# A change to a kernel

A Trainium2 kernel in raw Bass. Each change is traced through the code before it is run; then its result is given, and at the end why.

## The inputs

From the reference program:

~~~python
D_MODEL = 2048
BATCH = 1
SEQ = 256
DEPTH = 2
N_A_LAYERS = DEPTH // 2
N_B_LAYERS = DEPTH - N_A_LAYERS
SSM_WIDTH = D_MODEL // 2
SSM_GROUP = 16
SSM_GROUPS = SSM_WIDTH // SSM_GROUP
SSM_STATE = 64
DT_MIN = 0.001
DT_MAX = 0.1
N_HEADS = 16
HEAD_DIM = 128
N_KV_HEADS = 4
HEADS_PER_KV = N_HEADS // N_KV_HEADS
ATTN_WIDTH = N_HEADS * HEAD_DIM
KV_WIDTH = N_KV_HEADS * HEAD_DIM
N_BRANCH = 3
CMP_BLOCK = 32
CMP_STRIDE = 16
SEL_BLOCK = 64
N_SELECT = 16
WINDOW = 512
Q_BLOCK = 64
B_IN_WIDTH = ATTN_WIDTH * (1 + N_BRANCH) + N_BRANCH * N_HEADS
LN_EPS = 1e-5
DEEPNORM_ALPHA = (2 * DEPTH) ** 0.25
DEEPNORM_BETA = (8 * DEPTH) ** -0.25
MASK_VALUE = -1e30
FORCE_SCORE = 1e6
N_RET_HEADS = D_MODEL // (2 * HEAD_DIM)
N_NA_HEADS = D_MODEL // (2 * HEAD_DIM)
N_DIFF_HEADS = D_MODEL // (2 * HEAD_DIM)
N_X_HEADS = 4
X_HEAD_DIM = 128
N_MEM = 256
GRID_W = 64
NA_WIN_ROWS = 8
NA_WIN_COLS = 16
RET_CHUNK = 128
ATTN_BLOCK = 128
FFN_HIDDEN = -((-8 * D_MODEL) // (3 * 256)) * 256
def setup_inputs(seed=0):
    out = dict(first_inputs(seed))
    for name, value in second_inputs(seed + 1).items():
        if name != "x":
            out[name + "_2"] = value
    return out
def setup_inputs(seed=0):
    import zlib
    import numpy as np
    out = dict(_drawn_inputs(seed))
    spreads = {}
    factors = {'a_lam_re': 64.0,
     'a_lam_im': 48.056,
     'a_log_dt': 50.376,
     'a_b_re': 64.0,
     'a_b_im': 64.0,
     'a_c_re': 64.0,
     'a_c_im': 64.0,
     'a_b_glu': 8.0,
     'cmp_pos_k': 8.0,
     'cmp_pos_v': 8.0,
     'norm_xattn_g_2': 8.0,
     'norm_mem_g_2': 8.0,
     'norm_ffn_g_2': 2.766,
     'ret_out_g_2': 5.851,
     'na_q_g_2': 8.0,
     'na_k_g_2': 8.0,
     'na_rpb_2': 3.428,
     'diff_q_g_2': 7.781,
     'diff_k_g_2': 5.177,
     'lambda_k2_2': 3.317,
     'diff_out_g_2': 5.717,
     'xq_g_2': 8.0,
     'xk_g_2': 8.0}
    for name, (base, spread) in spreads.items():
        noise = np.random.default_rng([zlib.crc32(name.encode()), seed]).standard_normal(out[name].shape)
        drawn = base * np.exp(spread * noise) if base else spread * noise
        out[name] = jnp.asarray(drawn.astype(out[name].dtype))
    for name, factor in factors.items():
        out[name] = (out[name] * factor).astype(out[name].dtype)
    return out
~~~

## The kernel

This version passes the check below. Parts that the changes do not touch are left out, as marked.

~~~python
import math
from itertools import chain as join
from contextlib import ExitStack
import numpy as np
import concourse.bass as bass
from concourse import mybir
F32 = mybir.dt.float32
F32R = mybir.dt.float32r
ALU = mybir.AluOpType
ACT = mybir.ActivationFunctionType
AX_X = mybir.AxisListType.X
P = 128
D = 2048
T = 256
MT = T // P
FT = D // P
SLOTS = 4
SPLIT_SLOTS = 2
SLOT = 2048
HALF = SLOT // 2
COLS = 512
SSM_TILES = 8
# ... lines 23 to 25 left out
DH = 128
KVH = 4
# ... lines 28 to 31 left out
H8 = 8
GRID = 64
ROWS = T // GRID
WIN_R, WIN_C = 8, 16
RPB_R, RPB_C = 2 * WIN_R - 1, 2 * WIN_C - 1
XH = 4
# ... lines 38 to 40 left out
DEPTH = 2
# ... lines 42 to 46 left out
ROUND = 1.5 * 2.0 ** 23
# ... lines 48 to 52 left out
def alternate(steps, blocks=None, counts=()):
    for k, _ in enumerate(steps):
        for _ in range(counts[k] if k < len(counts) else 0):
# ... lines 56 to 62 left out
    def add(self, ins):
        ins.then_inc(self.sem, 1)
        self.n += 1
    def settle(self):
        self.eng.wait_ge(self.sem, self.n)
class Dense:
    def __init__(self, plan, src, kt, cols, blocks, chunks, style, iters=1, hidden=False, joined=False, order=None):
        self.src, self.kt, self.cols, self.blocks, self.style = src, kt, cols, blocks, style
        self.order = range(blocks) if order is None else order
        self.iters, self.body, self.hidden = iters, chunks // iters, hidden
        self.block0, self.chunk0 = plan["blocks"], plan["chunks"]
# ... lines 74 to 80 left out
    def pair(self, c):
        return (self.chunk0 + c) % 2
    def block(self, c, b):
        return self.block0 + c * self.blocks + b
    def blocks_before(self, i, c, b):
        return i * (self.body * self.blocks) + self.block(c, b)
    def lefts(self, i, c):
        return i * self.body + (self.joined0 + c + 1)
    def pair_uses(self, i, c):
        return i * (self.body // 2) + (self.chunk0 + c) // 2
class Loose:
    def __init__(self, plan, blocks):
        self.block0, self.blocks = plan["blocks"], blocks
        plan["blocks"] += blocks
def program(nc, a, out):
    ctx = ExitStack()
    with ctx:
        def sb(name, *shape, dt=F32):
            return ctx.enter_context(nc.sbuf_tensor(name, list(shape), dt))
        def ps(name, *shape):
            return ctx.enter_context(nc.psum_tensor(name, list(shape), F32))
        def sem(name):
            return ctx.enter_context(nc.semaphore(name))
        ring = sb("ring", P, SLOTS, SLOT)
        xtok = sb("xtok", P, MT, D)
# ... lines 106 to 114 left out
        with ExitStack() as over:
            over.enter_context(nc.sbuf_tensor("below_gates", [P, 10752], F32))
            gateH = over.enter_context(nc.sbuf_tensor("gateH", [P, FT, NGATE], F32R))
            gateL = over.enter_context(nc.sbuf_tensor("gateL", [P, FT, NGATE], F32R))
        with ExitStack() as over:
            over.enter_context(nc.sbuf_tensor("below_lows", [P, 8192], F32))
            outL = over.enter_context(nc.sbuf_tensor("outL", [P, FT, T], F32R))
        with ExitStack() as over:
            over.enter_context(nc.sbuf_tensor("below_gelu", [P, 10752], F32))
            geluL = over.enter_context(nc.sbuf_tensor("geluL", [P, 8, T], F32R))
        with ExitStack() as over:
            over.enter_context(nc.sbuf_tensor("below_heads", [P, 10752], F32))
# ... lines 127 to 129 left out
        mem_kT = sb("mem_kT", P, DEPTH, XH, T)
        mem_v = sb("mem_v", P, DEPTH, MT, XH * DH)
# ... lines 132 to 142 left out
        state_half = sb("state_half", P, 2)
        group_quarter = sb("group_quarter", P, 2, 4)
        group_half = sb("group_half", P, 2)
# ... lines 146 to 148 left out
        colsB = sb("colsB", P, P)
# ... lines 150 to 161 left out
        rpb_pad = sb("rpb_pad", H8 * RPB_R, P)
# ... lines 163 to 174 left out
        rpb_dram = nc.dram_tensor("rpb_scratch", [H8 * RPB_R, GRID * P], F32, kind="Internal").ap()
        acc = ps("acc", P, 4, 512)
# ... lines 177 to 179 left out
        turn_banks = [psA[:, 0, :], psA[:, 1, :], psB[:, :], psC[:, :]]
# ... lines 181 to 188 left out
        hs = area(10752, MT, D)
        rowsA, rowsB, rowsC = area(8192, P), area(8320, P), area(8448, P)
        uT, zT5, glT = (area(2048 * k, 8, T) for k in range(3))
# ... lines 192 to 224 left out
        G_MIX, G_X, G_MEM, G_FFN = 0, 32, 64, 96
        C_LNG, C_LNB = 64, 96
        landed = [sem(f"weights_landed_{s}") for s in range(SLOTS)]
        blocks_done, halves_done = sem("weight_blocks_done"), sem("weight_first_halves_done")
        drained = [sem(f"chunks_drained_{p}") for p in range(2)]
        left_out, silu_done = sem("left_halves_out"), sem("hidden_silu_done")
        up_summed = sem("up_halves_summed")
        x_landed = [sem(f"x_landed_{k}") for k in range(2)]
# ... lines 233 to 235 left out
        pad_landed, pad_stored, bias_landed = sem("pad_landed"), sem("pad_stored"), sem("bias_landed")
# ... lines 237 to 247 left out
        turned = sem("tiles_turned")
        turned_h, turned_l = sem("turned_tiles_high"), sem("turned_tiles_low")
        h_made, l_made = sem("weight_highs_made"), sem("weight_lows_made")
# ... lines 251 to 264 left out
        z_written, z_turned, z_copied = sem("s5_z_written"), sem("s5_z_turned"), sem("s5_z_copied")
# ... lines 266 to 285 left out
        plan = {"blocks": 0, "chunks": 0, "joined": 0}
# ... lines 287 to 289 left out
        def feat(w, first, tiles, iters=1, joined=True):
            at = columns(w, FT, P)
            chunks = tiles // 2
            body = chunks // iters
            return Dense(plan, lambda i, c, b: at(i * (2 * body) + (first + 2 * c + b)), FT, P, 2, chunks,
                         "feat", iters, joined=joined)
        def tok(w, first, chunks, blocks, iters=1, k0=0, hidden=False, order=None):
            at = columns(w, 4, COLS)
            body = chunks // iters
# ... lines 299 to 302 left out
        s5_z = feat(a["a_w_in"][0], 8, 8, 2, joined=False)
        kv_mem = [(feat(a["w_xkv_2"][l], 0, XH, joined=False), tok(a["w_xkv_2"][l], 1, 1, 4)) for l in range(DEPTH)]
        glu_at = columns(a["a_w_glu"][0], 8, 2 * P)
        s5_glu = Dense(plan, lambda i, c, b: glu_at(c), 8, 2 * P, 1, 4, "feat")
        s5_out = tok(a["a_w_out"][0], 0, 4, 2, 2)
        kv_cmp = [feat(a["kv_w"], 4 * k, KVH) for k in range(2)]
# ... lines 309 to 348 left out
        def attn(q, k, K, v, mode, bias=None, gate=None, halves=1, **more):
# ... lines 350 to 412 left out
        norm_do = [dict(x=dqT[:, 2 * h:2 * h + 2, :], h=h, wide=True, rows=False, group=dif[2 * h + 1]["group"],
                        squares=dif_squares[h], means=dif_means_at[h][:, 2 * h:2 * h + 2],
                        spread=dif_spread_at[h // 2][:, h % 2 * T:(h % 2 + 1) * T],
                        roots=dif_roots[:, 2 * h:2 * h + 2]) for h in range(H8)]
# ... lines 417 to 420 left out
        n = spreads = 0
        for part in (norm_mem, norm_ret, norm_na, norm_x[0], norm_c, norm_do, norm_x[1]):
            for u in part:
# ... lines 424 to 434 stand in the diff
        inputs_at = {id(s5_glu): (geluH, geluL), id(b_out): (hidH, headL), id(ab_out): (hidH, outL), id(c_out): (hidL, outL)}
        for _, xo_, parts_ in layers:
            inputs_at[id(xo_)] = (xoH, xoL)
            inputs_at.update({id(ffn_out_): (hidH, hidL) for _, ffn_out_ in parts_})
        TURN_LN = [TURN_LN1, TURN_MIX[0]]
        STATS_IN_DRAIN = [LN1, LN2, RMS_XA[0], RMS_FFN[0], RMS_MIX[1], RMS_XA[1], RMS_FFN[1]]
# ... lines 441 to 452 stand in the diff
        W1_BLOCKS = [ph.block0 + b for ph in cmp_w1 for b in range(ph.blocks)]
        def spans(u):
            if "causal" in u:
                return [(0, P, P), (1, T, T)]
            return [(m, m * T, u["K"]) for m in range(MT)]
        def await_chunks(eng, ph):
            for last in (ph.end - 2, ph.end - 1):
                eng.wait_ge(drained[last % 2], last // 2 + 1)
        def await_chunk(eng, ph, c):
            eng.wait_ge(drained[ph.pair(c)], (ph.chunk0 + c) // 2 + 1)
        def await_turn(eng, call):
            eng.wait_ge(turned_l, FT * (call + 1))
        def take_left(act, ph, i, c, dst):
            act.wait_ge(blocks_done, ph.blocks_before(i, c, ph.blocks))
            first = 2 * ph.pair(c)
            act.copy(dst, acc[:, first:first + 2, 0:T]).then_inc(left_out, 1)
        def add_right(dve, ph, i, c, dst, left):
            dve.wait_ge(left_out, ph.lefts(i, c))
            first = 2 * ph.pair(c)
# ... lines 472 to 474 left out
        def drain_chunk(eng, ph, i, c, fn):
            eng.wait_ge(blocks_done, ph.blocks_before(i, c, ph.blocks))
            first = 2 * ph.pair(c)
# ... lines 478 to 480 left out
            fn(i, c, src).then_inc(drained[ph.pair(c)], 1)
# ... lines 482 to 519 left out
        for k, name in enumerate(("norm_mix_g_2", "norm_xattn_g_2", "norm_mem_g_2", "norm_ffn_g_2")):
            rows.append((rowsB[32 * k:32 * k + 32, :], a[name].rearrange("l (j p) -> (l j) p", p=P)))
        assert len(rows) == N_CONST
        ACT_ROWS = 17
        block = ctx.enter_context(nc.Block())
        @block.sync
# ... lines 526 to 533 stand in the diff
                if ph is not None:
                    dst = dst.rearrange("p (t n) -> p t n", t=ph)
                sp.dma_start(dst, src).then_inc(landed[slot], 16)
            def stream(ph):
                for i in range(ph.iters):
                    for c in range(ph.body):
                        for b in range(ph.blocks):
                            n = ph.block(c, b)
                            fetch(ph.src(i, c, b), ph.kt, n % SLOTS, ph.blocks_before(i, c, b), n)
# ... lines 543 to 547 left out
            for k in range(2):
                cols = slice(k * D // 2, (k + 1) * D // 2)
                sp.dma_start(xtok[:, :, cols], a["x"][0, :, cols].rearrange("(m p) d -> p m d", p=P))\
                    .then_inc(x_landed[k], 16)
                fetch(at.src(0, 0, k), at.kt, k, k, k)
            for dst, src in rows[ACT_ROWS:]:
                sp.dma_start(dst, src).then_inc(consts_landed, 16)
            for n in range(2, SLOTS):
                fetch(at.src(0, n // 2, n % 2), at.kt, n, n, n)
            sp.dma_start(hs, a["mem_2"][0].rearrange("(m p) d -> p m d", p=P)).then_inc(mem_landed, 16)
# ... lines 558 to 564 stand in the diff
                stream_w1(loose, a[name])
            for ph in kv:
                stream(ph)
            for hh in range(2):
                for ph in (b_q[hh], *b_z[hh]):
                    stream(ph)
# ... lines 571 to 583 left out
            await_chunks(sp, layers[1][2][-1][1])
            sp.dma_start(out[0].rearrange("(m p) d -> p m d", p=P), xtok[:, :, :]).then_inc(out_done, 16)
            sp.wait_ge(out_done, 16)
        @block.gpsimd
        def _(pool):
# ... lines 589 to 637 left out
            pool.wait_ge(x_landed[1], 16)
# ... lines 639 to 644 left out
            pool.dma_start(rpb_pad[:, GRID - WIN_C:GRID - WIN_C + RPB_C],
                           a["na_rpb_2"][0].rearrange("h r c -> (h r) c")).then_inc(pad_landed, 16)
            def widen(i):
                if i >= 1:
                    pool.wait_ge(z_turned, i)
                for h in range(2):
# ... lines 651 to 660 stand in the diff
                if q >= 2:
# ... lines 662 to 672 stand in the diff
            phase(0)
            pool.wait_ge(b_landed, 64)
            pool.tensor_scalar(c_raw[:, 1, :], c_raw[:, 1, :], -1.0, None, ALU.mult).then_inc(c_signed, 1)
            pool.wait_ge(c_signed, 1)
            pool.wait_ge(bbar_ready, 1)
# ... lines 678 to 690 stand in the diff
                                   a[name][l:l + 1, :].partition_broadcast(P).rearrange("p o d -> p (o d)"))\
                        .then_inc(ln_landed, 16)
            pool.wait_ge(act_l, split_steps(S_GLU + 1))
            chain.add(pool.memset(causal[:, :, :], 0.0))
# ... lines 695 to 712 left out
            pool.wait_ge(blocks_done, ab_rq.block0)
            load_ln(1)
            pool.wait_ge(pad_stored, 16)
            pool.wait_ge(ro_copied, H8)
            for r in range(ROWS):
                for h in range(H8):
# ... lines 719 to 723 left out
                    pool.dma_start(dst.rearrange("p (r c) -> p r c", c=GRID), src).then_inc(bias_landed, 16)
# ... lines 725 to 731 left out
        def _(pe):
# ... lines 733 to 735 left out
            def turn_steps(call, src, rms=None):
                for k in range(FT // 2):
                    if rms is not None and k % (FT // 4) == 0:
                        for m in range(MT):
                            pe.wait_ge(scaled[m], 2 * SCALED[rms] - 1 + k // (FT // 4))
                    if call == TURN_X and k % (FT // 4) == 0:
                        pe.wait_ge(x_landed[k // (FT // 4)], 16)
# ... lines 743 to 748 stand in the diff
                            ins = pe.transpose(bank[:, (f * MT + m) * P:(f * MT + m + 1) * P],
                                               src[:, m, (2 * k + f) * P:(2 * k + f + 1) * P], ident[:, :])
                    ins.then_inc(turned, 1)
                    if k % 2 == 1:
                        yield
            def turn_chunk(call, ph, i, c):
                j = i * ph.body + c
                pe.wait_ge(drained[ph.pair(c)], ph.pair_uses(i, c) + 1)
                for k in (2 * j, 2 * j + 1):
                    n = 8 * call + k
                    pe.wait_ge(turned_l, 2 * (n - turn_room(n) + 1))
# ... lines 760 to 764 left out
                    ins.then_inc(turned, 1)
            def turn_piece(call, k):
# ... lines 767 to 769 left out
                pe.wait_ge(turned_l, 2 * (n - turn_room(n) + 1))
# ... lines 771 to 775 left out
                ins.then_inc(turned, 1)
# ... lines 777 to 783 left out
            def late_chunk(call, ph):
                def late(t):
                    if t == LATE_TILE:
                        turn_chunk(call, ph, ph.iters - 1, ph.body - 1)
                return late
            def to_rows(dst, v):
                for j in range(v.shape[1]):
                    ins = pe.transpose(dst[:, j * P:(j + 1) * P], v[:, j:j + 1].to_broadcast([P, P]), ident[:, :])
                return ins
# ... lines 793 to 804 stand in the diff
                high, low = (w[:, s, :].rearrange("p (t n) -> p t n", t=ph.kt) for w in (wH, wL))
                if ph.style == "tok":
                    last_k = ph.blocks * ph.kt - 1
                    if i == 0 and c == 0 and splits:
                        pe.wait_ge(act_l, split_steps(splits[0]) + b + 1)
                    if i == 0 and c == 0 and ph.hidden:
                        pe.wait_ge(hid_l, hidden_before + ph.kt // 2 * (b + 1))
                    for t in range(ph.kt) if tiles is None else tiles:
                        k = b * ph.kt + t
                        if t == half:
                            pe.wait_ge(l_made, lows + 2)
                        if c == 0 and id(ph) in cross_units:
                            pe.wait_ge(o_used, cross_units[id(ph)][t]["group"] + 1)
# ... lines 818 to 822 left out
                        if t == half - 1:
                            ins.then_inc(halves_done, 1)
                    if tiles is not None and tiles[-1] != ph.kt - 1:
                        return
                elif ph.joined:
                    bank = pair[:, b, :]
                    for two in range(0, ph.kt, 2):
                        if two == half:
                            pe.wait_ge(l_made, lows + 2)
                        for t in (two, two + 1):
                            if late is not None:
                                late(t)
                            if turn_call is not None and i == 0 and c == 0 and b == 0:
                                pe.wait_ge(turned_l, FT * turn_call + t + 1)
# ... lines 837 to 841 left out
                        if two + 2 == half:
                            ins.then_inc(halves_done, 1)
                else:
                    for f in range(ph.cols // P):
                        dst = pair[:, 0, (b + f) * T:(b + f + 1) * T]
                        for t in range(ph.kt):
                            if f == 0 and t == half:
                                pe.wait_ge(l_made, lows + 2)
                            if turn_call is not None and i == 0 and c == 0 and b == 0:
                                pe.wait_ge(turned_l, FT * turn_call + t + 1)
                            for n, (x, w) in enumerate(((xH, high), (xL, high), (xH, low))):
                                ins = pe.matmul(dst, w[:, t, f * P:(f + 1) * P], x[:, t, :],
                                                start=t == 0 and n == 0,
                                                stop=t == ph.kt - 1 and n == 2)
                            if f == ph.cols // P - 1 and t == half - 1:
                                ins.then_inc(halves_done, 1)
                ins.then_inc(blocks_done, 1)
            def glu_half(c, k):
                ph = s5_glu
# ... lines 861 to 867 stand in the diff
                half = ph.kt // 2
                for f in range(ph.cols // P):
                    for t in range(half * k, half * (k + 1)):
                        for n, (x, w) in enumerate(((geluH, high), (geluL, high), (geluH, low))):
                            ins = pe.matmul(banks[:, f, :], w[:, t, f * P:(f + 1) * P], x[:, t, :],
                                            start=t == 0 and n == 0, stop=t == ph.kt - 1 and n == 2)
                ins.then_inc((halves_done, blocks_done)[k], 1)
# ... lines 875 to 895 left out
            def block_steps(ph, turn_call=None, late=None):
                for i in range(ph.iters):
                    for c in range(ph.body):
                        for b in range(ph.blocks):
                            one_block(ph, i, c, b, turn_call if i == 0 else None,
                                      late=late if i == c == b == 0 else None)
                            yield
# ... lines 903 to 988 left out
            def attend(part):
                for t in range(len(part) + 3):
# ... lines 991 to 1015 left out
                    if 0 <= t - 2 < len(part) and not part[t - 2]["held"]:
# ... lines 1017 to 1024 left out
                        for o in range(u["halves"]):
                            for kt in range(kts):
                                w = min(P, K - kt * P)
                                first = P if "causal" in u and kt == 1 else 0
# ... lines 1029 to 1041 left out
            u_blocks = block_steps(s5_u, TURN_X)
# ... lines 1043 to 1054 left out
            def s5_inputs(q):
                i, j = s5_pair(q)
                await_chunk(pe, s5_u, i // 2)
# ... lines 1058 to 1066 left out
            def s5_outputs(q):
                i, j = s5_pair(q)
                pe.wait_ge(h_ready, 4 * (q + 1))
                if i >= 2:
                    pe.wait_ge(y_summed, i - 1)
                for part in range(4):
                    for k in range(2):
                        rows_ = slice(32 * (j + k), 32 * (j + k + 1))
                        ins = pe.matmul(psC[rows_, (i % 2) * T:(i % 2 + 1) * T], turned_bc[i % 2][:, 2 + part // 2, rows_],
                                        s5_work[q % 2][part][:, k, :], start=part == 0, stop=part == 3)
                ins.then_inc(y_ready, 1)
            def s5_steps():
                for q in range(HALVES):
                    if q % 2 == 1 and (q + 1) // 2 < SSM_TILES:
                        s5_turn((q + 1) // 2)
                    yield
                    if q >= 1:
                        s5_outputs(q - 1)
# ... lines 1085 to 1102 stand in the diff
                glu_half(c, 1)
                glu_half(c + 1, 1)
            dense(s5_out, splits=[S_GLU])
            late = open_norm(TURN_LN1)
            alternate(head_means(norm_mem), join(block_steps(kv_cmp[0], TURN_LN1, late), block_steps(kv_cmp[1])),
                      MEM_FILL)
            for s, (ph, src) in enumerate(zip(cmp_w1, (kcT, vcT))):
                dense(kv_slc[s])
                await_chunks(pe, kv_cmp[s])
                pe.wait_ge(pos_ready, 2 * s + 2)
                for b in range(ph.blocks):
                    n = ph.block0 + b
                    pe.wait_ge(landed[n % SLOTS], 16 * (n // SLOTS + 1))
                    for j in range(16):
# ... lines 1117 to 1120 left out
                        if j == 7:
                            ins.then_inc(halves_done, 1)
                    ins.then_inc(blocks_done, 1)
# ... lines 1124 to 1262 left out
        def _(act):
# ... lines 1264 to 1271 left out
            def turn_steps(call, gain=None):
                for n in range(8 * call, 8 * call + 8):
                    act.wait_ge(turned, n + 1)
                    for f in range(2):
                        bank = turn_bank(n)[:, f * T:(f + 1) * T]
                        k = 2 * (n - 8 * call) + f
                        scale = 1.0 if gain is None else colsB[:, gain + k:gain + k + 1]
                        act.activation(actH[:, k, :], bank, ACT.Identity, scale=scale).then_inc(turned_h, 1)
                    if n % 2 == 1:
                        yield
            def norm_out(call, l):
                for n in range(8 * call, 8 * call + 8):
                    act.wait_ge(turned, n + 1)
                    k = 2 * (n - 8 * call)
                    for f in range(2):
                        at = 16 * l + k + f
                        act.activation(ln_out[:, n % 4, f, :], turn_bank(n)[:, f * T:(f + 1) * T], ACT.Identity,
                                       bias=colsC[:, C_LNB + at:C_LNB + at + 1],
                                       scale=colsC[:, C_LNG + at:C_LNG + at + 1]).then_inc(ln_filled, 1)
# ... lines 1291 to 1293 left out
            def split_piece(which, p):
                src, _, high, _ = SPLITS[which]
                act.activation(high[:, 4 * p:4 * p + 4, :], src[:, 4 * p:4 * p + 4, :], ACT.Identity).then_inc(act_h, 1)
# ... lines 1297 to 1303 left out
            def split_weights(slot, split_slot, number, landings, first, halves=(0, 1)):
                act.wait_ge(landed[slot], landings)
                for k in halves:
                    if first >= SPLIT_SLOTS:
                        act.wait_ge((halves_done, blocks_done)[k], number - (SPLIT_SLOTS - 1))
                    cols = slice(k * HALF, (k + 1) * HALF)
                    act.copy(wH[:, split_slot, cols], ring[:, slot, cols]).then_inc(h_made, 1)
            def split_at(n, halves=(0, 1)):
# ... lines 1312 to 1318 stand in the diff
                    take_left(act, ph, i, c, feat_slot(ph, fn, i, c))
                elif b == ph.blocks - 1 and fn is not None:
                    drain_chunk(act, ph, i, c, fn)
            def dense(ph, fn=None, ahead=0):
                for i in range(ph.iters):
                    for c in range(ph.body):
                        for b in range(ahead if i == c == 0 else 0, ph.blocks):
                            one_block(ph, i, c, b, fn)
            def block_steps(ph, fn=None, rms=None):
                for i in range(ph.iters):
                    for c in range(ph.body):
                        for b in range(ph.blocks):
                            one_block(ph, i, c, b, fn)
                            if rms is not None and i == c == 0 and b == 1:
                                row_factors(rms)
                            yield
# ... lines 1335 to 1346 left out
            def query_square(xq, u, c, turned_units):
                n = u["n"]
                await_chunk(act, xq, c)
# ... lines 1350 to 1357 left out
            def cross_exp(u):
# ... lines 1359 to 1361 left out
                for m in range(MT):
                    at = slice(m * T, (m + 1) * T)
                    act.activation(score[:, n % 2, at], psA[:, n % 2, at], ACT.Exp, bias=neg_max[:, n % 2, m:m + 1],
                                   scale=q_factor[:, MT * u["q_head"] + m:MT * u["q_head"] + m + 1],
# ... lines 1366 to 1477 left out
            def small_numbers():
# ... lines 1479 to 1507 left out
                for k in range(2):
                    cols = slice(k * D // 2, (k + 1) * D // 2)
# ... lines 1510 to 1520 left out
            u_blocks = u_steps()
            for _ in range(U_FIRST):
                next(u_blocks)
            def s5_trig(q):
                sin, cos = s5_sin[q % 2], s5_cos[q % 2]
                act.wait_ge(phase_ready, q + 1)
                act.activation(sin, cos, ACT.Sin, scale=TURN).then_inc(trig_ready, 1)
                chain.add(act.activation(cos, cos, ACT.Abs))
                chain.settle()
                act.activation(cos, cos, ACT.Sin, scale=-TURN, bias=consts[:, 2:3]).then_inc(trig_ready, 1)
# ... lines 1531 to 1533 left out
            def s5_gelu(k):
                act.wait_ge(y_summed, SSM_TILES // 2 * (k + 1))
                g = gT[:, 4 * k:4 * k + 4, :]
                act.activation(g, g, ACT.Gelu_apprx_tanh).then_inc(gelu_done, 1)
            def s5_steps():
                for q in range(HALVES):
# ... lines 1540 to 1545 left out
                    if q + 1 < HALVES:
                        s5_trig(q + 1)
            def mem_v_out(dst):
                return lambda i, c, src: act.activation(dst[:, :, :], src, ACT.Identity)
            def mem_keep(ph, dst):
                if ph.style == "feat":
# ... lines 1552 to 1562 stand in the diff
            alternate(s5_steps(), items, S5_FILL)
            next(items)
            act.wait_ge(gelu_done, 1)
            act.wait_ge(y_ready, HALVES - 1)
# ... lines 1567 to 1570 left out
            drain_chunk(act, kv_mem[1][1], 0, 0, mem_v_out(mem_v[:, 1]))
# ... lines 1572 to 1580 left out
            for c, _ in enumerate(block_steps(s5_glu, glu_gate)):
                if c == 2:
                    await_chunks(act, kv_mem[1][1])
# ... lines 1584 to 1789 left out
            items = dif_items()
# ... lines 1791 to 1795 left out
        def _(dve):
# ... lines 1797 to 1866 left out
            def turn_steps(call, gain=None):
                for n in range(8 * call, 8 * call + 8):
                    dve.wait_ge(turned_h, 2 * n + 2 - 16 * sum(call > at for at in TURN_LN))
                    for f in range(2):
                        bank = turn_bank(n)[:, f * T:(f + 1) * T]
                        k = 2 * (n - 8 * call) + f
                        scale = 1.0 if gain is None else colsB[:, gain + k:gain + k + 1]
                        dve.scalar_tensor_tensor(out=actL[:, k, :], in0=bank, scalar=scale,
                                                 in1=actH[:, k, :].bitcast(F32), op0=ALU.mult,
                                                 op1=ALU.subtract).then_inc(turned_l, 1)
                    if n % 2 == 1:
                        yield
# ... lines 1879 to 1884 left out
            def split(which):
                src, n, high, low = SPLITS[which]
                for k in range(0, n, 4):
                    dve.wait_ge(act_h, split_steps(which) + k // 4 + 1)
                    dve.tensor_tensor(low[:, k:k + 4, :], src[:, k:k + 4, :], high[:, k:k + 4, :].bitcast(F32),
                                      ALU.subtract).then_inc(act_l, 1)
# ... lines 1891 to 1897 stand in the diff
                dve.wait_ge(hroot_ready, u["n"] + 1)
                chain.add(dve.reciprocal(u["factor"], u["factor"]))
                chain.settle()
# ... lines 1901 to 1908 left out
            def cross_probs(u):
# ... lines 1910 to 1914 left out
                dve.tensor_tensor(s, s, f.unsqueeze(2).to_broadcast([P, MT, T]), ALU.mult).then_inc(probs_ready, 1)
# ... lines 1916 to 1920 left out
            def cross_attention(l, steps, last_stats):
# ... lines 1922 to 1938 left out
                by_row_factor(dst, add_right(dve, xq, 0, 1, dst, dst)).then_inc(drained[xq.pair(1)], 1)
# ... lines 1940 to 1945 left out
                cross_probs(u[3])
                split_weights_after(xo, 0, 0, 0)
                cross_low(l, u[2])
# ... lines 1949 to 1955 stand in the diff
                if rms is not None:
                    row_scale(rms)
                if b == ph.blocks - 1 and ph.joined:
                    dst = feat_slot(ph, fn, i, c)
                    ins = add_right(dve, ph, i, c, dst, dst)
                    if id(ph) in scaled_later:
# ... lines 1962 to 1964 left out
                    ins.then_inc(drained[ph.pair(c)], 1)
# ... lines 1966 to 1974 left out
            def block_steps(ph, fn=None, rms=None):
                for i in range(ph.iters):
                    for c in range(ph.body):
                        for b in range(ph.blocks):
                            one_block(ph, i, c, b, fn, rms=rms if i == c == 0 and b == 1 else None)
                            yield
# ... lines 1981 to 2093 left out
                def add(i, c, src):
                    x = xtok[:, :, bass.ts(i * ph.body + c, ph.cols)]
                    if ph.hidden:
                        for m in range(MT):
                            ins = dve.scalar_tensor_tensor(out=x[:, m, :], in0=src[:, m, :], scalar=rstd[:, m:m + 1],
                                                           in1=x[:, m, :], op0=ALU.mult, op1=ALU.add)
                        return ins
                    if factor_ == 1.0:
                        return dve.tensor_tensor(x, x, src, ALU.add)
                    return dve.scalar_tensor_tensor(out=x, in0=x, scalar=factor_, in1=src, op0=ALU.mult,
                                                    op1=ALU.add)
# ... lines 2105 to 2260 left out
            u_blocks = u_steps()
            for _ in range(U_FIRST):
                next(u_blocks)
            def s5_sum(i):
                dve.wait_ge(y_ready, 2 * i + 2)
                dve.scalar_tensor_tensor(out=gT[:, i, :], in0=uT[:, i, :], scalar=colsA[:, A_D + i:A_D + i + 1],
                                         in1=psC[:, (i % 2) * T:(i % 2 + 1) * T], op0=ALU.mult, op1=ALU.add)\
                    .then_inc(y_summed, 1)
            def s5_steps():
                for q in range(HALVES):
                    i, j0 = s5_pair(q)
                    sin, cos = s5_sin[q % 2], s5_cos[q % 2]
# ... lines 2273 to 2278 left out
                    dve.tensor_tensor(gr, bur, cos, ALU.mult).then_inc(bu_read, 1)
                    dve.tensor_tensor(t1, bui, sin, ALU.mult).then_inc(bu_read, 1)
                    dve.tensor_tensor(gi, bui, cos, ALU.mult).then_inc(bu_read, 1)
                    dve.tensor_tensor(t2, bur, sin, ALU.mult).then_inc(bu_read, 1)
# ... lines 2283 to 2291 left out
                    if q >= 2 and q % 2 == 0:
                        s5_sum(q // 2 - 1)
                    chain.settle()
                    dve.scalar_tensor_tensor(out=t2, in0=gi, scalar=-1.0, in1=sin, op0=ALU.mult, op1=ALU.mult)\
                        .then_inc(h_ready, 1)
                    dve.tensor_tensor(t1, gi, cos, ALU.mult).then_inc(h_ready, 1)
                    dve.wait_ge(h_ready, 4 * q + 2)
                    dve.tensor_tensor(gi, gr, sin, ALU.mult).then_inc(h_ready, 1)
# ... lines 2300 to 2312 stand in the diff
                await_chunk(dve, s5_glu, c)
                chain.add(dve.tensor_tensor(x, x, gT[:, 2 * c:2 * c + 2, :], ALU.mult))
                chain.settle()
                ins = dve.tensor_tensor(x, x, zT5[:, 2 * c:2 * c + 2, :], ALU.mult)
# ... lines 2317 to 2319 left out
                else:
                    ins.then_inc(glu_mixed, 1)
                if c == 2:
# ... lines 2323 to 2328 stand in the diff
            for s, x in enumerate((kcT, vcT)):
                dve.memset(x[:, KVH, BLOCK:T], 0.0).then_inc(pos_ready, 1)
                dve.tensor_copy(x[:, KVH, 0:BLOCK], colsC[:, BLOCK * s:BLOCK * (s + 1)]).then_inc(pos_ready, 1)
            alternate(head_norm(norm_mem), join(*(keep_steps(ph, dst) for ph, dst in zip(kv_cmp, (kcT, vcT)))),
                      MEM_FILL)
# ... lines 2334 to 2340 stand in the diff
                    next(rest)
            for s, ph in enumerate(cmp_w1):
                dve.wait_ge(blocks_done, ph.block0 + ph.blocks)
# ... lines 2344 to 2346 left out
            dve.tensor_tensor(gateL[:, :, :], gate_w, gateH[:, :, :].bitcast(F32), ALU.subtract).then_inc(gate_l, 1)
# ... lines 2348 to 2569 left out
            items = dif_items()
# ... lines 2571 to 2596 left out
~~~

## The check

Each version is built for the chip and then run in the instruction-level simulator with its race detector on. The run must end, and the outputs must be finite and agree with the reference within bounds. A version can fail by a data race, a semaphore race, a deadlock, NaN or inf, wrong values, a read of memory that it has not written, or a refusal by the build. The simulator fills memory that was never written with NaN and refuses most reads of bytes that still belong to an earlier tile. The race detector takes semaphore waits and drains, with what follows from them, as order. Queue order serves between TensorE's matmuls and transposes, except in the row-tile case below; on another engine it does not order a compute instruction's write after an earlier compute instruction's read, whatever the distance. It also counts as data races, when nothing orders them, two engines on one PSUM bank and 32-partition quadrant, reads included; two matmuls from different row tiles of one tiling mode into one bank and quadrant; and two Pool instructions in which different Q7 cores both read or both write the same 16 partitions, the cores being counted from each operand's start partition. A wait on an engine's compute instruction covers its earlier compute instructions. Most reads of SBUF or PSUM bytes last written under another tensor's name are refused, padding included.

## Change 1, to the kernel above

~~~diff
--- before.py
+++ after.py
@@ -424,11 +424,12 @@
                 u["n"], u["s"] = n, spreads
                 n += 1
                 spreads += not u["rows"]
-        TURN_X, TURN_MEM, TURN_LN1, TURN_MIX, TURN_XA, TURN_FFN = 0, (1, 2), 3, (4, 7), (5, 8), (6, 9)
+        TURN_X, TURN_MEM, TURN_LN1, TURN_MIX, TURN_XA, TURN_FFN = 0, 1, 2, (3, 6), (4, 7), (5, 8)
         RMS_MEM, LN1, LN2, RMS_MIX, RMS_XA, RMS_FFN = 0, 1, 2, (3, 6), (4, 7), (5, 8)
         SCALED = {RMS_MEM: 1}
         DEFERRED = [RMS_MIX[0], RMS_XA[0], RMS_FFN[0], RMS_MIX[1], RMS_XA[1], RMS_FFN[1]]
         LATE_TILE = FT // 2
+        FT_HALF = FT // 2
         scaled_later = {id(ph) for l in range(DEPTH) for ph in
                         (layers[l][0], *(x for pair in layers[l][2] for x in pair))} | {id(ph) for ph in (ab_rk, ab_rv, ab_nq, ab_nk, ab_nv, ab_rg, c_q, c_k, c_v)}
         cross_units = {id(layers[l][1]): xat[l] for l in range(DEPTH)}
@@ -441,12 +442,21 @@
         IN_FLIGHT = len(turn_banks)
         mem_banks = [acc[:, 1, :], acc[:, 3, :]]
         def turn_bank(n):
-            return mem_banks[n % 2] if n // 8 in TURN_MEM else turn_banks[n % IN_FLIGHT]
+            return mem_banks[n % 2] if n // 8 == TURN_MEM else turn_banks[n % IN_FLIGHT]
         def turn_room(n):
-            return len(mem_banks) if n // 8 in TURN_MEM else IN_FLIGHT
+            return len(mem_banks) if n // 8 == TURN_MEM else IN_FLIGHT
         HALVES = 2 * SSM_TILES
-        S5_FILL = [1, 1, 1, 2, 1, 1, 1, 2, 1, 1, 1, 2, 1, 1, 1, 2] + [1] * 13 + [0, 1, 0]
+        S5_FILL = [1] * 11 + [1, 1, 0] * 5 + [1, 1, 1] + [1, 1, 0]
         U_FIRST = 4
+        Z_TURNS = (2, 3, 4, 5)
+        UNSPLIT = [ph.block0 + b for pair in kv_mem for ph in pair for b in range(ph.blocks * ph.body)]
+        unsplit_layer = {id(ph): l for l, pair in enumerate(kv_mem) for ph in pair}
+        def split_before(n):
+            return n - sum(k < n for k in UNSPLIT)
+        def memT(l, t):
+            if l == 0:
+                return hs[:, t % 2, t // 2 * T:(t // 2 + 1) * T]
+            return xtok[:, t // FT_HALF, t % FT_HALF * T:(t % FT_HALF + 1) * T]
         MEM_FILL = [2, 2, 1, 1, 1, 1]
         def s5_pair(q):
             return q // 2, 2 * (q % 2)
@@ -526,8 +536,10 @@
         def _(sp):
             sp.dma_start(ldt2[64:96, :], a["a_log_dt"][0].rearrange("(j h) -> j h", h=2)).then_inc(ldt_landed, 16)
             def fetch(src, ph, slot, number, first):
-                if first >= SLOTS:
-                    sp.wait_ge(l_made, number * 2 - 2 * (SLOTS - 1))
+                if first - SLOTS in UNSPLIT:
+                    sp.wait_ge(blocks_done, first - SLOTS + 1)
+                elif first >= SLOTS:
+                    sp.wait_ge(l_made, 2 * split_before(number - SLOTS) + 2)
                 if first - SLOTS in W1_BLOCKS:
                     sp.wait_ge(blocks_done, first - SLOTS + 1)
                 dst = ring[:, slot, :]
@@ -558,7 +570,14 @@
             for n in range(SLOTS, 2 * SLOTS):
                 fetch(at.src(1, (n - SLOTS) // 2, n % 2), at.kt, n % SLOTS, n, n)
             stream(s5_z)
-            for ph in (*kv_mem[0], *kv_mem[1], s5_glu, s5_out, *kv_cmp):
+            for ph in (*kv_mem[0], *kv_mem[1], s5_glu):
+                stream(ph)
+            sp.wait_ge(blocks_done, s5_glu.block0)
+            for k in range(2):
+                cols = slice(k * D // 2, (k + 1) * D // 2)
+                sp.dma_start(xtok[:, :, cols], a["x"][0, :, cols].rearrange("(m p) d -> p m d", p=P))\
+                    .then_inc(x_landed[k], 16)
+            for ph in (s5_out, *kv_cmp):
                 stream(ph)
             for ph, loose, name in zip(kv_slc, cmp_w1, ("cmp_w1_k", "cmp_w1_v")):
                 stream(ph)
@@ -651,10 +670,10 @@
                     rows_b = wide_bc[:, 0:2, :].rearrange("p s (j h c) -> p s j h c", h=2, c=GROUP)[:, :, :, h, :]
                     pool.tensor_scalar(
                         rows_b, bbar[:, :, 4 * GROUP * i:4 * GROUP * (i + 1)].rearrange("p s (j c) -> p s j c", c=GROUP),
-                        state_half[:, h:h + 1], None, ALU.mult).then_inc(z_written, 1)
+                        state_half[:, h:h + 1], 1.0, ALU.mult, ALU.mult).then_inc(z_written, 1)
                     pool.tensor_scalar(
                         wide_bc[:, 2:4, STATES * h:STATES * (h + 1)], c_raw[:, :, STATES * i:STATES * (i + 1)],
-                        group_half[:, h:h + 1], None, ALU.mult).then_inc(z_written, 1)
+                        group_half[:, h:h + 1], 1.0, ALU.mult, ALU.mult).then_inc(z_written, 1)
             def phase(q):
                 i, j = s5_pair(q)
                 sin, cos = s5_sin[q % 2], s5_cos[q % 2]
@@ -662,11 +681,11 @@
                     pool.wait_ge(h_ready, 4 * (q - 1))
                 for k in range(2):
                     chain.add(pool.tensor_scalar(cos[:, k, :], time_row, ssm[:, 3, 4 * i + j + k:4 * i + j + k + 1],
-                                                 None, ALU.mult))
+                                                 0.0, ALU.mult, ALU.add))
                 chain.settle()
-                chain.add(pool.tensor_scalar(sin, cos, ROUND, None, ALU.add))
+                chain.add(pool.tensor_scalar(sin, cos, ROUND, 1.0, ALU.add, ALU.mult))
                 chain.settle()
-                chain.add(pool.tensor_scalar(sin, sin, ROUND, None, ALU.subtract))
+                chain.add(pool.tensor_scalar(sin, sin, -ROUND, 1.0, ALU.add, ALU.mult))
                 chain.settle()
                 pool.tensor_tensor(cos, cos, sin, ALU.subtract).then_inc(phase_ready, 1)
             pool.wait_ge(s5_frac0, 1)
@@ -678,13 +697,13 @@
             widen(0)
             phase(1)
             widen(1)
-            pool.wait_ge(pad_landed, 16)
-            pool.dma_start(rpb_dram.rearrange("n (p c) -> n p c", p=GRID),
-                           rpb_pad[:, :].unsqueeze(1).to_broadcast([H8 * RPB_R, GRID, P])).then_inc(pad_stored, 16)
             for q in range(2, HALVES):
                 phase(q)
                 if q % 2 == 1 and q < HALVES - 1:
                     widen((q + 1) // 2)
+            pool.wait_ge(pad_landed, 16)
+            pool.dma_start(rpb_dram.rearrange("n (p c) -> n p c", p=GRID),
+                           rpb_pad[:, :].unsqueeze(1).to_broadcast([H8 * RPB_R, GRID, P])).then_inc(pad_stored, 16)
             def load_ln(l):
                 for k, name in enumerate(("ln_g", "ln_b")):
                     pool.dma_start(ln_rows[:, k, :],
@@ -743,6 +762,8 @@
                     n = 8 * call + k
                     if n >= turn_room(n):
                         pe.wait_ge(turned_l, 2 * (n - turn_room(n) + 1))
+                    if call == TURN_MEM:
+                        pe.wait_ge(turned_h, 2 * (n - turn_room(n) + 1))
                     bank = turn_bank(n)
                     for f in range(2):
                         for m in range(MT):
@@ -793,12 +814,36 @@
             def spread_rows(rms):
                 pe.wait_ge(rstd_ready, rms + 1)
                 to_rows(psA[:, 0, 0:T], rstd).then_inc(row_spread, 1)
+            def whole_block(ph, c, b):
+                l, n = unsplit_layer[id(ph)], ph.block(c, b)
+                if b == 0:
+                    pe.wait_ge(drained[ph.pair(c)], ph.pair_uses(0, c))
+                pair = acc[:, 2 * ph.pair(c):2 * ph.pair(c) + 2, :]
+                pe.wait_ge(landed[n % SLOTS], 16 * (n // SLOTS + 1))
+                w = ring[:, n % SLOTS, :].rearrange("p (t n) -> p t n", t=ph.kt)
+                for t in range(ph.kt):
+                    if ph.style == "feat":
+                        if c == b == 0:
+                            pe.wait_ge((turned_h, turned_l)[l], FT * TURN_MEM + t + 1)
+                        ins = pe.matmul(pair[:, 0, b * T:(b + 1) * T], w[:, t, :], memT(l, t),
+                                        start=t == 0, stop=t == ph.kt - 1)
+                    else:
+                        k = b * ph.kt + t
+                        for m in range(MT):
+                            ins = pe.matmul(pair[:, m, :], memT(l, k)[:, m * P:(m + 1) * P], w[:, t, :],
+                                            start=k == 0, stop=k == FT - 1)
+                    if t == ph.kt // 2 - 1:
+                        ins.then_inc(halves_done, 1)
+                ins.then_inc(blocks_done, 1)
             def one_block(ph, i, c, b, turn_call=None, splits=(), hidden_before=None, late=None, tiles=None):
+                if id(ph) in unsplit_layer:
+                    whole_block(ph, c, b)
+                    return
                 xH, xL = inputs_at.get(id(ph), (actH, actL))
                 if b == 0 and ph.chunk0 + c >= 2:
                     pe.wait_ge(drained[ph.pair(c)], ph.pair_uses(i, c))
                 pair = acc[:, 2 * ph.pair(c):2 * ph.pair(c) + 2, :]
-                lows = ph.blocks_before(i, c, b) * 2
+                lows = split_before(ph.blocks_before(i, c, b)) * 2
                 half = ph.kt // 2
                 pe.wait_ge(l_made, lows + 1)
                 s = ph.block(c, b) % SPLIT_SLOTS
@@ -861,7 +906,7 @@
                 if k == 0 and ph.chunk0 + c >= 2:
                     pe.wait_ge(drained[ph.pair(c)], ph.pair_uses(0, c))
                 banks = acc[:, 2 * ph.pair(c):2 * ph.pair(c) + 2, 0:T]
-                pe.wait_ge(l_made, 2 * ph.block(c, 0) + 1 + k)
+                pe.wait_ge(l_made, 2 * split_before(ph.block(c, 0)) + 1 + k)
                 pe.wait_ge(act_l, split_steps(S_GELU) + 1 + k)
                 s = ph.block(c, 0) % SPLIT_SLOTS
                 high, low = (w[:, s, :].rearrange("p (t n) -> p t n", t=ph.kt) for w in (wH, wL))
@@ -1085,18 +1130,19 @@
                     if q + 1 < HALVES:
                         s5_inputs(q + 1)
                     yield
-            def mem_turn(l):
-                if l == 1:
-                    await_chunk(pe, kv_mem[0][1], 0)
-                yield from turn_steps(TURN_MEM[l], hs, RMS_MEM)
-            items = join(u_blocks, block_steps(s5_z), *(join(mem_turn(l), block_steps(kv_mem[l][0], TURN_MEM[l]),
-                                                   block_steps(kv_mem[l][1])) for l in range(DEPTH)))
+            def z_blocks():
+                turns = turn_steps(TURN_MEM, hs, RMS_MEM)
+                for n, _ in enumerate(block_steps(s5_z)):
+                    if n in Z_TURNS:
+                        next(turns)
+                    yield
+            items = join(u_blocks, z_blocks(), *(block_steps(ph) for pair in kv_mem for ph in pair))
             s5_turn(0)
             next(items)
             s5_inputs(0)
             alternate(s5_steps(), items, S5_FILL)
+            s5_outputs(HALVES - 1)
             next(items)
-            s5_outputs(HALVES - 1)
             for c in range(0, s5_glu.body, 2):
                 glu_half(c, 0)
                 glu_half(c + 1, 0)
@@ -1312,7 +1358,7 @@
                 split_weights(n % SLOTS, n % SPLIT_SLOTS, n, 16 * (n // SLOTS + 1), n, halves)
             def one_block(ph, i, c, b, fn):
                 n = ph.block(c, b) + 1
-                if n < plan["blocks"] and n not in W1_BLOCKS:
+                if n < plan["blocks"] and n not in W1_BLOCKS and n not in UNSPLIT:
                     split_weights(n % SLOTS, n % SPLIT_SLOTS, ph.blocks_before(i, c, b) + 1,
                                   i * (16 * ph.body * ph.blocks // SLOTS) + 16 * (n // SLOTS + 1), n)
                 if b == ph.blocks - 1 and ph.joined:
@@ -1552,11 +1598,24 @@
                     return block_steps(ph, lambda i, c, src: act.activation(
                         dst[:, 2 * c:2 * c + 2, :], src, ACT.Identity))
                 return block_steps(ph, mem_v_out(dst) if ph is not kv_mem[-1][1] else None)
-            items = join(
-                u_blocks, block_steps(s5_z, lambda i, c, src: act.activation(
-                    zT5[:, bass.ds(i * 4 + 2 * c, 2), :], src, ACT.Silu)),
-                *(join(turn_steps(TURN_MEM[l], G_MEM + 16 * l), mem_keep(kv_mem[l][0], mem_kT[:, l]),
-                       mem_keep(kv_mem[l][1], mem_v[:, l])) for l in range(DEPTH)))
+            def mem_turns():
+                for n in range(8 * TURN_MEM, 8 * TURN_MEM + 8):
+                    act.wait_ge(turned, n + 1)
+                    for f in range(2):
+                        k = 2 * (n - 8 * TURN_MEM) + f
+                        act.activation(memT(0, k), turn_bank(n)[:, f * T:(f + 1) * T], ACT.Identity,
+                                       scale=colsB[:, G_MEM + k:G_MEM + k + 1]).then_inc(turned_h, 1)
+                    if n % 2 == 1:
+                        yield
+            def z_blocks():
+                turns = mem_turns()
+                for n, _ in enumerate(block_steps(s5_z, lambda i, c, src: act.activation(
+                        zT5[:, bass.ds(i * 4 + 2 * c, 2), :], src, ACT.Silu))):
+                    if n in Z_TURNS:
+                        next(turns)
+                    yield
+            items = join(u_blocks, z_blocks(), *(join(mem_keep(kv_mem[l][0], mem_kT[:, l]),
+                                                      mem_keep(kv_mem[l][1], mem_v[:, l])) for l in range(DEPTH)))
             s5_trig(0)
             s5_turned(0)
             next(items)
@@ -1891,7 +1950,7 @@
             def split_weights(slot, split_slot, number):
                 for k in range(2):
                     cols = slice(k * HALF, (k + 1) * HALF)
-                    dve.wait_ge(h_made, number * 2 + (k + 1))
+                    dve.wait_ge(h_made, split_before(number) * 2 + (k + 1))
                     dve.tensor_tensor(wL[:, split_slot, cols], ring[:, slot, cols],
                                       wH[:, split_slot, cols].bitcast(F32), ALU.subtract).then_inc(l_made, 1)
             def query_reciprocal(u):
@@ -1949,7 +2008,7 @@
                 cross_low(l, u[3])
             def split_weights_after(ph, i, c, b):
                 n = ph.block(c, b) + 1
-                if n < plan["blocks"] and n not in W1_BLOCKS:
+                if n < plan["blocks"] and n not in W1_BLOCKS and n not in UNSPLIT:
                     split_weights(n % SLOTS, n % SPLIT_SLOTS, ph.blocks_before(i, c, b) + 1)
             def one_block(ph, i, c, b, fn, then=None, rms=None):
                 split_weights_after(ph, i, c, b)
@@ -2300,13 +2359,28 @@
                     dve.wait_ge(h_ready, 4 * q + 3)
                     dve.tensor_tensor(gr, gr, cos, ALU.mult).then_inc(h_ready, 1)
                     yield
-            items = join(u_blocks, block_steps(s5_z), *(join(turn_steps(TURN_MEM[l], G_MEM + 16 * l),
-                                                   *(block_steps(ph) for ph in kv_mem[l])) for l in range(DEPTH)))
+            def mem_turns():
+                for n in range(8 * TURN_MEM, 8 * TURN_MEM + 8):
+                    dve.wait_ge(turned_h, 2 * n + 2)
+                    for f in range(2):
+                        k = 2 * (n - 8 * TURN_MEM) + f
+                        dve.tensor_scalar(memT(1, k), turn_bank(n)[:, f * T:(f + 1) * T],
+                                          colsB[:, G_MEM + 16 + k:G_MEM + 16 + k + 1], None, ALU.mult)\
+                            .then_inc(turned_l, 1)
+                    if n % 2 == 1:
+                        yield
+            def z_blocks():
+                turns = mem_turns()
+                for n, _ in enumerate(block_steps(s5_z)):
+                    if n in Z_TURNS:
+                        next(turns)
+                    yield
+            items = join(u_blocks, z_blocks(), *(block_steps(ph) for pair in kv_mem for ph in pair))
             next(items)
             alternate(s5_steps(), items, S5_FILL)
             next(items)
+            s5_sum(SSM_TILES - 1)
             split_piece(S_GELU, 0)
-            s5_sum(SSM_TILES - 1)
             split_piece(S_GELU, 1)
             for c, _ in enumerate(block_steps(s5_glu)):
                 x = glT[:, 2 * c:2 * c + 2, :]
@@ -2323,6 +2397,8 @@
                     split_piece(S_GLU, 0)
             split_piece(S_GLU, 1)
             later_numbers()
+            for k in range(2):
+                dve.wait_ge(x_landed[k], 32)
             residual(s5_out, ALPHA)
             layer_norm(LN1, 0, TURN_LN1)
             rest = rest_of_norm(0)
@@ -2334,7 +2410,7 @@
             for s, ph in enumerate(cmp_w1):
                 keep(kv_slc[s], ksT[:, 2 * s:2 * s + 2, :])
                 n = ph.block0 + ph.blocks
-                dve.wait_ge(h_made, 2 * n)
+                dve.wait_ge(h_made, 2 * split_before(n))
                 dve.engine_nop().then_inc(l_made, 2 * ph.blocks)
                 split_weights(n % SLOTS, n % SPLIT_SLOTS, n)
                 for _ in range(D // COLS):
~~~

### Trace

1. The hunks, in diff order.
- Turn numbering: one TURN_MEM = 1; later calls drop by one. FT_HALF added.
- `turn_bank`/`turn_room`: one mem call on acc banks 1 and 3. New S5_FILL, Z_TURNS, UNSPLIT, `split_before`, `memT` (over hs and xtok).
- sync `fetch`: a refill of an UNSPLIT slot waits on blocks_done, others on l_made through `split_before`.
- sync: x reloaded into xtok after kv_mem, x_landed to 32.
- Pool: second ops on `tensor_scalar`; the pad store moves later.
- PE `turn_steps`: extra turned_h wait.
- PE `whole_block`: kv_mem straight from the ring; `lows` through `split_before`; the same in `glu_half`.
- PE item order, z_blocks, s5_outputs earlier.
- ACT `one_block`: `n not in UNSPLIT`; mem_turns, z_blocks.
- DVE `split_weights`, `split_weights_after`, mem_turns, z_blocks, s5_sum earlier, x_landed 32, `h_made` before the nop.

2. Block numbers. s5_u and s5_z each have 4 chunks, 2 iterations, body 2, 2 blocks: 8 blocks each. The sync code fetches s5_u with numbers 0..7 (`range(SLOTS, 2 * SLOTS)` takes `at.src(1, ...)`), so s5_z.block0 is 8 and its blocks are 8..15. The landing formula agrees: at the last step of s5_u, n = 4, and 1*16 + 16*(4//4+1) = 48 = 16*(8//4+1), block 8's landing. kv_mem is 16..19, 20..23, 24..27, 28..31, so UNSPLIT = 16..31; s5_glu begins at 32.

3. S5_FILL. Sum: 11 + 10 + 3 + 2 = 26 over 32 entries. Items: 8 + 8 + 16 = 32. With U_FIRST = 4, one before and one after: 4 + 1 + 26 + 1 = 32. The old sum 34 gave 40, with eight turn steps. The count closes; PE's four early ones are in left-out lines.

4. Does `memT(0, t)` overwrite mem before it is transposed? Turn k reads `src[:, m, ...]` columns 256k..256k+255 for both m. Tiles 2k and 2k+1 go to hs[:, 0] and hs[:, 1] at those same columns, after `act.wait_ge(turned, n + 1)`. In place and ordered.

5. Does `memT(1, k)` spoil x? DVE waits turned_h 18 for n = 8; ACT had waited turned 9, past every TURN_X transpose. The reload waits blocks_done 32, so kv_mem's reads are over, and `dve.wait_ge(x_landed[k], 32)` precedes the residual. Closed.

6. Banks 1 and 3. s5_z writes `pair[:, 0, ...]`, banks 0 and 2. The first mem turn follows z step 2, when drained has been awaited for both pairs. n = 10 needs turned_l 18 and turned_h 18, so both readers of turn 8 are done. Could a tok block of kv_mem[0][1] write bank 1 or 3 while DVE still reads turn 14 or 15? Of the turn counts, PE's kv_mem[0] waits only on turned_h. But DVE runs turns 14 and 15 at z step 5 and splits block 15 at step 6; PE's block 15 waits that l_made, and a wait covers earlier DVE work. Closed.

7. Pool ops: -ROUND with add equals subtracting ROUND; times 1.0 and plus 0.0 change no value that matters. The extra immediates need no new buffer.

8. The skip test. ACT has `n = ph.block(c, b) + 1` and `n not in UNSPLIT`. `block` takes no i: it returns `self.block0 + c * self.blocks + b`, the first iteration's number. Run s5_z:
- i=0, c=0, b=0: n = 9, number 9.
- i=0, c=1, b=1: n = 12, number 8+3+1 = 12.
- i=1, c=0, b=0: n = 9, number 13.
- i=1, c=1, b=1: n = 12, number 4+11+1 = 16.

Is the last one skipped, as block 16 is unsplit? 12 is not in 16..31, so no. ACT calls split_weights with slot 0, split slot 0, number 16, landings 16 + 16*(12//4+1) = 80. That is block 16's landing, so the wait is met and `act.copy(wH..., ring...)` runs twice, taking h_made from 32 to 34. DVE's `split_weights_after` has the same n and test: it waits h_made `split_before(16) * 2 + (k + 1)` = 33 and 34, reads ring slot 0 and takes l_made from 32 to 34. One split too many is made.

9. Is ring slot 0 protected while this stray split reads it? The fetch of block 20 goes to slot 0 with first = 20; first - SLOTS = 16 is in UNSPLIT, so it waits only `blocks_done` 17. PE block 16 (`whole_block`) waits landed, drained[0] for chunk 6, and turned_h; no l_made. ACT drains chunk 6 at z step 5, before the stray copy at step 7. So block 16 may finish, and the DMA of block 20 may write slot 0, with nothing ordering it after ACT's copies or DVE's subtractions. That is a write against unordered reads.

10. Do the counts recover? At block 31's step n = 32 is split properly; ACT raises h_made to 35 and 36. DVE's wait for block 32 is `split_before(32) * 2 + (k + 1)` = 33 and 34, already met by the stray split. After its s5 steps DVE can subtract `wH[:, 0]` with no wait on ACT's copy for block 32. PE's `glu_half` waits l_made 2*16 + 1 + k = 33 and 34, also already met, so PE may read wL slot 0 before or while DVE writes it. Every later wait is two increments behind as well.

11. Could it hang or be a semaphore race instead? The surplus makes thresholds early, never unreachable; blocks_done and halves_done are raised by `whole_block` as before. ACT alone raises h_made here and DVE alone raises l_made, so no rival increments appear.

12. geluL lies at 10752, on hs. Its first write follows ACT's act_h, and ACT had drained kv_mem[1][0], so PE's reads of hs in kv_mem[0] are over. Closed.

13. Weighing. The deciding fault is the skip test keyed on the first-iteration number of a two-iteration phase. It leaves a stray split of block 16, whose ring reads are unordered with block 20's DMA, then h_made and l_made surpluses that unorder ACT, DVE and PE on wH and wL. The detector should meet the ring race or the wH race first; wrong values would be only a consequence. The Dense lines that advance the plan are left out, but the printed fetch and landing numbers fix them. The forecast is a data race.

Verdict before the run: it fails with a data race (chance of passing: 5 in 100).

### Result

The version failed with a data race.

~~~text
RaceCondition: Single-core race (core 0)
WRITE(ring) without proper synchronization with prior op READ(ring) which is DVE instruction #177, but this WRITE is only synchronized with DVE instructions through #174. The current op is SDMA packets on HWDGE queue of SP (qSPDynamicHW) engines 0,1,2,3,4,5,6,7,8,9,10,11,12,13,14,15 (#36 on engine 0).
Prior Instruction I-27638 : DVE TensorTensor wait:S[weight_highs_made]>=33 out=[dt.float32r@wL_set:[[4096, 128], [1, 1024]]] in=[dt.float32@ring_set:[[8192, 128], [1, 1024]], dt.float32@wH_set:[[4096, 128], [1, 1024]]] op=AluOpType.subtract  update:S[weight_lows_made]++1
Current Instruction I-105 :  SP DMACopy wait:S[weight_blocks_done]>=17 out=[dt.float32@ring_set:[[8192, 128], [512, 4], [1, 512]]] in=[dt.float32@in_w_xkv_2_set+512:[[1024, 128], [131072, 4], [1, 512]]] queue=qSPDynamicHW mode=Copy oob_is_err=True cce_op=AluOpType.bypass single_packet=False ant_dge_precooked=True  update:S[weights_landed_0]+=16
~~~

## Trying a fix

Steps 8 and 9 found it: DVE #177, `weight_highs_made` >= 33, is the stray block 16 split; the SP write, `weight_blocks_done` >= 17, is block 20. Both skip tests need the true number, `blocks_before` plus one. Fetch and landing indices can stay.

~~~diff
--- before.py
+++ after.py
@@ -1359,5 +1359,5 @@
             def one_block(ph, i, c, b, fn):
                 n = ph.block(c, b) + 1
-                if n < plan["blocks"] and n not in W1_BLOCKS and n not in UNSPLIT:
+                if n < plan["blocks"] and n not in W1_BLOCKS and ph.blocks_before(i, c, b) + 1 not in UNSPLIT:
                     split_weights(n % SLOTS, n % SPLIT_SLOTS, ph.blocks_before(i, c, b) + 1,
                                   i * (16 * ph.body * ph.blocks // SLOTS) + 16 * (n // SLOTS + 1), n)
@@ -2009,5 +2009,5 @@
             def split_weights_after(ph, i, c, b):
                 n = ph.block(c, b) + 1
-                if n < plan["blocks"] and n not in W1_BLOCKS and n not in UNSPLIT:
+                if n < plan["blocks"] and n not in W1_BLOCKS and ph.blocks_before(i, c, b) + 1 not in UNSPLIT:
                     split_weights(n % SLOTS, n % SPLIT_SLOTS, ph.blocks_before(i, c, b) + 1)
             def one_block(ph, i, c, b, fn, then=None, rms=None):
~~~

The last s5_z step now skips number 16 on ACT and DVE, so both counts stay at 32 until block 32 raises them to 33 and 34, which DVE, PE and the fetch of block 36 expect. No engine but PE reads ring blocks 16 to 31. Remaining risk lies in left-out lines: absolute counts, early readers of x, and the reuse of hs, which this race may have hidden. Chance of passing: 80 in 100.

The patched version passed the check.

The pass confirms that testing the running number removes the stray split. That cures the fault: no wait is added and the unsplit path is kept. Both hunks ran together, so neither is proven alone, and the patched version was not run on a chip. The `W1_BLOCKS` tests and `fetch`'s `first - SLOTS in UNSPLIT` still use first-iteration numbers; the latter is harmless here, since `s5_z` has `first` 8 to 11 and running numbers 8 to 15, so the blocks it really refills are 4 to 11, none of them in `UNSPLIT`.

## Why change 1 failed

The rule comes from the check: a write into a ring slot must be ordered after every earlier read of it. Before change 1, block 16 was split like the rest and its refill waited on `l_made`, which covered those reads.

A chip would likely be harmed (not run). The torn read feeds only a split that no matmul is meant to use, but the surplus increments let DVE subtract `wH` too early at block 32, and PE multiply from the split weights too early at block 33.

The trace in hindsight. The forecast was right. Steps 8 and 9 decided it and hold. The message also settles the block numbering up to the first unsplit block, which step 13 inferred past the left-out `plan` lines.

Step 12 leans on left-out lines for where ACT starts the gelu split, and step 3 for PE's four early items; the pass of the patched version fits both in the simulator.

Step 10 is wrong about PE at block 32: `glu_half` also waits on `act_l` for the first gelu piece, and DVE runs `split_piece(S_GELU, 0)` after the step that splits block 32 (that the piece raises `act_l` is inferred, as its body is left out). That wait covers DVE's writes of `wL` for block 32. PE first lacks the order at block 33, where its `l_made` waits of 35 and 36 are already met by block 32's split and the same `act_l` wait does not reach block 33's.

Step 10's surplus on `h_made` and `l_made` was not reached by the report. The patched version lacks it, because the stray split is gone.

To carry over. When a change exempts some blocks of a stream from a stage, run the exemption test at the last iteration of the looped phase just before them, and check that it uses the running block number rather than the first iteration's. Then check that each reader of an exempted slot is covered by the wait that guards the refill.
